# A change to a kernel

A Trainium2 kernel in Tile for eight cores. Each change is traced through the code before it is run; then its result is given, and at the end why.

## The inputs

From the reference program:

~~~python
D_MODEL = 1024
BATCH = 1
SEQ = 512
DEPTH = 2
GRID_W = 64
CTX_LEN = 256
N_MOD = 9
EPS = 1e-6
D_FF = int(round(8 * D_MODEL / 3 / 256)) * 256
HEAD_DIM = 64
GROUP_WIDTH = D_MODEL // 4
MIX_WIDTH = 4 * GROUP_WIDTH
RET_HEADS = GROUP_WIDTH // HEAD_DIM
RET_QK_DIM = HEAD_DIM
RET_V_DIM = HEAD_DIM
RET_CHUNK = 128
RET_THETA = 10000.0
FNET_GROUPS = GROUP_WIDTH // HEAD_DIM
FNET_GROUP_DIM = HEAD_DIM
ATT_Q_HEADS = GROUP_WIDTH // HEAD_DIM
ATT_KV_HEADS = ATT_Q_HEADS // 2
ATT_GROUP = ATT_Q_HEADS // ATT_KV_HEADS
ATT_QBLOCK = 128
ROPE_THETA = 10000.0
GM_GROUPS = GROUP_WIDTH // HEAD_DIM
GM_GROUP_DIM = HEAD_DIM
GM_CHUNK = 128
PROJ_WIDTHS = (RET_HEADS * RET_QK_DIM, RET_HEADS * RET_QK_DIM, RET_HEADS * RET_V_DIM, RET_HEADS * RET_V_DIM,
               FNET_GROUPS * FNET_GROUP_DIM,
               ATT_Q_HEADS * HEAD_DIM, ATT_KV_HEADS * HEAD_DIM, ATT_KV_HEADS * HEAD_DIM,
               GM_GROUPS * GM_GROUP_DIM, GM_GROUPS * GM_GROUP_DIM)
~~~

The reference program's inputs, by name, type and shape, before any split over the cores:

~~~text
x: bfloat16 [1, 512, 1024]
c: bfloat16 [1, 1024]
ctx: bfloat16 [1, 256, 1024]
c_ctx: bfloat16 [1024]
ada_w: bfloat16 [2, 1024, 9216]
ada_b: bfloat16 [2, 9216]
norm_ffn1: bfloat16 [2, 1024]
ffn1_w_gu: bfloat16 [2, 1024, 5632]
ffn1_w_down: bfloat16 [2, 2816, 1024]
norm_mix: bfloat16 [2, 1024]
w_in: bfloat16 [2, 1024, 2304]
ret_log_decay_fwd: bfloat16 [2, 4]
ret_log_decay_bwd: bfloat16 [2, 4]
ret_norm: bfloat16 [2, 256]
att_q_norm: bfloat16 [2, 64]
att_k_norm: bfloat16 [2, 64]
gmlp_norm: bfloat16 [2, 256]
gmlp_w_s: bfloat16 [2, 4, 128, 128]
gmlp_b_s: bfloat16 [2, 4, 128]
w_out: bfloat16 [2, 1024, 1024]
norm_ffn2: bfloat16 [2, 1024]
ffn2_w_gu: bfloat16 [2, 1024, 5632]
ffn2_w_down: bfloat16 [2, 2816, 1024]
final_norm: bfloat16 [1024]
~~~

## The kernel

This version passes the check below. Parts that the changes do not touch are left out, as marked.

~~~python
from collections import deque
import numpy as np
import ml_dtypes
import concourse.bass as bass
import concourse.tile as tile
from concourse import mybir
from concourse.masks import make_identity
F32 = mybir.dt.float32
BF = mybir.dt.bfloat16
ALU = mybir.AluOpType
AF = mybir.ActivationFunctionType
AX = mybir.AxisListType
# ... lines 13 to 38 left out
def _tables():
# ... lines 40 to 56 left out
    kk = np.stack([kc, ks], 1)
    qc = np.concatenate([rc * f(0.125), ac], -1).reshape(6, 128, 128).transpose(1, 0, 2)
    qs = np.concatenate([rs * f(0.125), as_], -1).reshape(6, 128, 128).transpose(1, 0, 2)
    qq = np.stack([np.stack([t[:, [s, 2 + 2 * s, 3 + 2 * s]] for t in (qc, qs)], 1) for s in range(2)])
# ... lines 61 to 65 left out
    for s in range(2):
        sl = slice(256 * s, 256 * s + 256)
        t = np.concatenate([np.cos(ang[:, sl]), np.sin(ang[:, sl])], 1)
        dl.append(t.reshape(4, 128, 512).transpose(1, 0, 2))
        sl = slice(128 * s, 128 * s + 128)
        t = np.concatenate([np.cos(angc[:, sl]), np.sin(angc[:, sl])], 1)
        dc.append(t.reshape(2, 128, 256).transpose(1, 0, 2))
    d = np.arange(64, dtype=np.float64)
    angd = 2 * np.pi * np.outer(d, d) / 64
    cd = np.stack([np.cos(angd) / np.sqrt(512 * 64.0), -np.sin(angd) / np.sqrt(512 * 64.0),
                   np.cos(angd) / np.sqrt(256 * 64.0), -np.sin(angd) / np.sqrt(256 * 64.0)], 1)
    bf = ml_dtypes.bfloat16
    return dict(
        kk=np.ascontiguousarray(kk.reshape(128, 1536), f),
        qq=np.ascontiguousarray(qq.reshape(2, 128, 768), f),
# ... lines 81 to 83 left out
        so=np.stack([np.zeros((128, 1), f), np.full((128, 1), 256, f)]),
    )
def kernel(tc: tile.TileContext, ins: dict, outs: list) -> None:
    from contextlib import ExitStack
    with ExitStack() as es:
        _build(tc, ins, outs, es)
def _build(tc, ins, outs, es):
    nc = tc.nc
    V, S, P, T, Y = nc.vector, nc.scalar, nc.gpsimd, nc.tensor, nc.sync
    tabs = {k: nc.inline_tensor(v, name="tab_" + k) for k, v in _tables().items()}
    cst = es.enter_context(tc.sbuf_pool(name="cst", bufs=1))
    wts = es.enter_context(tc.sbuf_pool(name="wts", bufs=1))
    wk = es.enter_context(tc.sbuf_pool(name="wk", bufs=2))
    psp = es.enter_context(tc.psum_pool(name="psp", bufs=1))
    def bank(tag="mm", bufs=5, dt=F32, n=512):
        return psp.tile([128, n], dt, name="ps_" + tag, tag=tag, bufs=bufs)
    def small(dt=F32, n=512):
        return bank("sm", 3, dt, n)
    pid = Y.partition_id()
    hd = pid // 2
    sd = pid % 2
    pid_v = V.partition_id()
    sd_v = pid_v % 2
    sd_t = T.partition_id() % 2
    xt = wk.tile([128, 4, 128], BF, name="xt", tag="xt", bufs=1)
# ... lines 109 to 114 stand in the diff
    so = cst.tile([128, 1], F32, name="so")
    S.dma_start(out=rowsA[2:10, :], in_=ins["c"][0].rearrange("(k p) -> k p", p=128))
    S.dma_start(out=rowsA[10:18, :], in_=ins["c_ctx"].rearrange("(k p) -> k p", p=128))
    S.dma_start(out=rowsA[0:2, :], in_=ins["norm_ffn1"][:, :])
    S.dma_start(out=ct[:], in_=ins["ctx"][0].rearrange("(t p) d -> p t d", p=128))
    for j, nm in enumerate(("ret_log_decay_fwd", "ret_log_decay_bwd")):
        S.dma_start(out=lgb[:, 2 * j : 2 * j + 2], in_=ins[nm].rearrange("l a -> a l").broadcast_to([128, 2]))
    S.dma_start(out=xt[:], in_=ins["x"][0].rearrange("(t p) d -> p t d", p=128))
    loads = deque()
    loaded = set()
    issued = []
    def pace(dma, after):
        if after is not None:
            tc.add_manual_dep(dma.ins, after.ins.name, mybir.DependencyInfo(mybir.DependencyClass.Sync, mybir.DependencyReason.DATA), reason="paced load")
    def pump(after=None):
        key, us, fn = loads.popleft()
        dma = fn()
        if after is not None:
            pace(dma, after)
        if us >= 0.1:
            ahead = us
            for prev, cost in reversed(issued):
                ahead += cost
                if ahead > WINDOW[0] and len(issued) > 5:
                    pace(dma, prev)
                    break
            issued.append((dma, us))
        if all(k != key for k, _, _ in loads):
            loaded.add(key)
    def need(*keys):
        for key in keys:
            while key not in loaded:
                pump()
    def mm(out, lhsT, rhs, start, stop):
        T.matmul(out, lhsT=lhsT, rhs=rhs, start=start, stop=stop)
    def later(key, us, out, in_):
        loads.append((key, us, lambda: Y.dma_start(out=out, in_=in_)))
    ada = {}
    def ada_own(i):
        ada[i] = wk.tile([128, 8, 128], BF, name=f"ada_{i}", tag=f"recL{i}", bufs=1)
        src = ins["ada_w"][0].rearrange("(k p) f -> p k f", p=128)
        later(f"ada_{i}", 1.4, ada[i][:], src[:, :, bass.ds(pid * 128 + 1024 * i, 128)])
    wgu, wdn = {}, {}
    def load_ffn(l, w):
        gu = ins[f"ffn{w}_w_gu"][l].rearrange("(k p) f -> p k f", p=128)
        dn = ins[f"ffn{w}_w_down"][l]
        key = f"gu{l}{w}"
        def tile_first(ab, k0, cell):
            def go():
                if (l, w) not in wgu:
                    wgu[l, w] = wts.tile([128, 2, 8, FC], BF, name=f"wgu{l}{w}", tag="wgu", bufs=2)
                return Y.dma_start(out=wgu[l, w][:, ab, k0 : k0 + 4], in_=gu[:, k0 : k0 + 4, bass.ds(pid * FC + D_FF * ab, FC)])
            return go
        for ab in range(2):
            for k0 in (0, 4):
                loads.append((key, 1.1, tile_first(ab, k0, None)))
        def dn_a():
            wdn[l, w] = wts.tile([128, 3, 1024], BF, name=f"wdn{l}{w}", tag="wdn", bufs=2)
            return Y.dma_start(out=wdn[l, w][:, 0:2, :], in_=dn[0:256].rearrange("(k p) f -> p k f", p=128))
        loads.append((f"dn{l}{w}", 1.6, dn_a))
        loads.append((f"dn{l}{w}", 0.6, lambda: Y.dma_start(out=wdn[l, w][0:96, 2, :], in_=dn[256:352])))
    adaf = {0: [None] * 3, 1: [None] * 3}
    def load_ada(l):
        src = ins["ada_w"][l].rearrange("(k p) f -> p k f", p=128)
        def piece(j, k0):
            def go():
                if l == 0 and j == 2:
                    t = wk.tile([128, 4, 384], BF, name=f"adaf{l}{j}", tag="smrl" if k0 else "pTl", bufs=1)
                else:
                    t = wts.tile([128, 4, 384], BF, name=f"adaf{l}{j}", tag="adaf", bufs=4)
                if k0 == 0:
                    adaf[l][j] = []
                adaf[l][j].append(t)
                return Y.dma_start(out=t[:], in_=src[:, k0 : k0 + 4, bass.ds(pid * 1152 + 384 * j, 384)])
            return go
        for j in range(3):
            for k0 in (0, 4):
                loads.append((f"adaf{l}{j}", 1.2, piece(j, k0)))
    win_k, win_q, wout = {}, {}, {}
    def load_win(l):
        wi = ins["w_in"][l].rearrange("(k p) f -> p k f", p=128)
        kv = pid // 4
# ... lines 197 to 199 left out
        for key, d, tag, n, off in ((f"wink{l}", win_k, "wink", 320, offs), (f"winq{l}", win_q, "winq", 512, offq)):
            def go(j, o, d=d, tag=tag, n=n):
                def f():
                    if j == 0:
                        d[l] = wts.tile([128, 8, n], BF, name=f"{tag}{l}", tag=tag)
                    return Y.dma_start(out=d[l][:, :, 64 * j : 64 * j + 64], in_=wi[:, :, bass.ds(o, 64)])
                return f
            for j, o in enumerate(off):
                loads.append((key, 0.73, go(j, o)))
    def load_wout(l):
        w = wts.tile([128, 4, 2, 128], BF, name=f"wout{l}", tag=f"wout{l}")
        src = ins["w_out"][l].rearrange("(g h p) d -> g p h d", g=4, p=64)
        for j, (top, bot) in enumerate(((0, 3), (1, 2))):
            later(f"wout{l}", 0.37, w[0:64, :, j, :], src[top])
            later(f"wout{l}", 0.37, w[64:128, :, j, :], src[bot])
        wout[l] = w
    def load_rows():
        for l in range(2):
            later("rowsB", 0.05, rowsB[9 * l : 9 * l + 9, :], ins["ada_b"][l : l + 1, bass.ds(pid * 1152, 1152)].rearrange("a (j p) -> (a j) p", p=128))
        later("rowsB", 0.05, rowsB[18:20, :], ins["norm_mix"][:, :])
# ... lines 220 to 236 stand in the diff
    V.tensor_copy(out=idb[:], in_=idf[:])
    ones = cst.tile([128, 1], BF, name="ones")
# ... lines 239 to 251 stand in the diff
            inc = cc.remote_dma_broadcast_einops(dst, src, remote_sem=cc.sems[0], repeat=pat)
            cc.wait_inc(cc.sems[0], inc, acquire=[dst])
    def alltoall(dst, src, stream):
        with tc.collective(replica_groups=GROUPS, shared_outs=[dst], sems=1, stream=stream) as cc:
            inc = cc.remote_dma_broadcast_einops(dst, src, remote_sem=cc.sems[0], rearrange="R p S f -> S p R f")
            cc.wait_inc(cc.sems[0], inc, acquire=[dst])
    rp = small(BF, 1024)
    T.transpose(rp[:, 0:32], rowsA[:], idb[0:32, 0:32])
# ... lines 260 to 270 stand in the diff
        G1[l] = cst.tile([128, 3, 2], F32, name=f"g1{l}")
        gate[l] = cst.tile([128, 3, 2], F32, name=f"gate{l}")
        shb[l] = cst.tile([128, 3, 8, 2], BF, name=f"shb{l}")
    g1first = cst.tile([128, 2], F32, name="g1first")
    shfirst = cst.tile([128, 8, 2], BF, name="shfirst")
    def ada_first(i):
        if f"ada_{i}" not in loaded:
            pump()
        ps = small()
        for k in range(8):
# ... lines 281 to 291 stand in the diff
        for j in range(9):
            need(f"adaf{l}{j // 3}")
            for k in range(8):
                mm(ps[:, 2 * j : 2 * j + 2], lhsT=adaf[l][j // 3][k // 4][:, k % 4, 128 * (j % 3) : 128 * (j % 3) + 128], rhs=cs[:, :, k], start=(k == 0), stop=(k == 7))
            if j % 3 == 2 and j < 8:
                yield
        am = wk.tile([128, 9, 2], F32, name="am", tag="am", bufs=1)
        V.tensor_tensor(
            out=am[:], in0=ps[:, 0:18].rearrange("p (a b) -> p a b", b=2),
            in1=rTB[:, 9 * l : 9 * l + 9].unsqueeze(2).broadcast_to([128, 9, 2]), op=ALU.add,
        )
        ag = wk.tile([128, 8, 18], F32, name="ag", tag="ag", bufs=1)
        gather(ag[:], am[:].rearrange("p a b -> p (a b)"), "A")
        yield
        gv = ag[:].rearrange("p r (j c) -> p (r j) c", c=2)
        V.tensor_copy(out=mod[l][:].unsqueeze(2), in_=gv.rearrange("p (i k) c -> p i k c", k=8)[:, :, bass.ds(pid_v, 1), :])
        V.tensor_copy(out=shb[l][:], in_=gv.rearrange("p (w g) c -> p w g c", w=3)[:, :, 0:8, :])
        for w, col in ((0, None), (1, 18), (2, 20)):
            nrm = rTA[:, l : l + 1] if w == 0 else rTB[:, col + l : col + l + 1]
            V.tensor_scalar(out=G1[l][:, w, :], in0=mod[l][:, 3 * w + 1, :], scalar1=1.0, scalar2=nrm, op0=ALU.add, op1=ALU.mult)
            V.tensor_scalar(out=gate[l][:, w, :], in0=mod[l][:, 3 * w + 2, :], scalar1=(1.0 if w == 1 else 0.5), scalar2=None, op0=ALU.mult)
    cond = {"C": 1, "L0": 0, "L1": 0}
    h = {c: cst.tile([128, 256], F32, name="h" + c) for c in ("C", "L0", "L1")}
    def load_h(c, src):
        tp = small(BF, 1024)
        for j in range(2):
            T.transpose(tp[:, j * 128 : j * 128 + 128], src[:, j, :], idb[:])
        V.tensor_copy(out=h[c][:], in_=tp[:, 0:256])
# ... lines 320 to 322 left out
    NGF = {"C": ngf[:, 0], "L0": ngf[:, 1], "L1": ngf[:, 2]}
    NG = {"C": ngb[:, 0], "L0": ngb[:, 1], "L1": ngb[:, 2]}
    rtok = cst.tile([128, 3, 2], F32, name="rtok")
    CI = {"C": 0, "L0": 1, "L1": 2}
    sqs, nns = {}, {}
    def pay_a(c, g1):
        n = wk.tile([128, NW], F32, name="nn", tag="nn" + c, bufs=1)
        sq = wk.tile([128, 256], BF, name="sq", tag="sq")
        S.activation(out=sq[:], in_=h[c][:], func=AF.Square)
        last = V.tensor_scalar(out=n[:].bitcast(BF)[:, 0:256], in0=h[c][:], scalar1=g1, scalar2=None, op0=ALU.mult)
        sqs[c], nns[c] = sq, n
        return last
    def sumsq(c, dst):
        ps = small()
        for j in range(2):
            mm(ps[:, j : j + 1], lhsT=sqs[c][:, j * 128 : j * 128 + 128], rhs=ones[:], start=True, stop=True)
        V.tensor_copy(out=dst, in_=ps[:, 0:2])
# ... lines 340 to 346 left out
        V.tensor_reduce(out=tot[:], in_=NGF[c][:, :, 128:130].rearrange("p r j -> p j r"), axis=AX.X, op=ALU.add)
        rstd(tot[:], 2, 1.0 / 1024, dst)
    def rms(c):
        rms_total(c, rtok[:, CI[c], :])
    biasf = {}
    def bias_ffn(l, w, sh):
        need(f"gu{l}{w}")
        ps = small()
        b = cst.tile([128, 3, 2, 2], F32, name=f"bias{l}{w}", tag="biasf", bufs=2)
        for m in range(3):
            sz = FSZ[m]
            for ab in range(2):
                o = 4 * m + 2 * ab
                for k in range(8):
                    mm(ps[0:sz, o : o + 2], lhsT=wgu[l, w][:, ab, k, 128 * m : 128 * m + sz], rhs=sh[:, k, :], start=(k == 0), stop=(k == 7))
        V.tensor_copy(out=b[:, 0:2].rearrange("p a b c -> p (a b c)"), in_=ps[:, 0:8])
        V.tensor_copy(out=b[0:96, 2].rearrange("p b c -> p (b c)"), in_=ps[0:96, 8:12])
        biasf[l, w] = b
    bmk = cst.tile([128, 2, 320], F32, name="bmk")
    bmq = cst.tile([128, 2, 512], F32, name="bmq")
    def bias_mix(l):
        for cn in range(2):
# ... lines 369 to 442 left out
        ps = small()
        for r in range(8):
            mm(ps[:, 0:256], lhsT=idb[:], rhs=recs[c][:, r, :], start=(r == 0), stop=(r == 7))
        V.scalar_tensor_tensor(out=h[c][:], in0=ps[:, 0:256], scalar=gate[l][:, wi, cond[c] : cond[c] + 1], in1=h[c][:], op0=ALU.mult, op1=ALU.add)
# ... lines 447 to 449 left out
    kk = cst.tile([128, 2, 6, 128], F32, name="kk")
    qq = cst.tile([128, 2, 3, 128], F32, name="qq")
# ... lines 452 to 454 left out
    gn = cst.tile([128, 4, 2, 64], BF, name="gn")
# ... lines 456 to 470 left out
        V.tensor_copy(out=rTB[:], in_=tp[:, 0:32])
    LW = 640
    gmask = {}
    def decay_masks():
        scratch = wk.tile([128, 3, LW], F32, name="it", tag="mgl", bufs=1)
        it = scratch[:, 2].bitcast(mybir.dt.int32)
        P.iota(it, pattern=[[1, LW]], base=-384, channel_multiplier=-1)
        V.tensor_copy(out=lgf[:, 0:4], in_=lgb[:])
        V.tensor_scalar(out=lgf[:, 4:6], in0=lgb[:, 2:4], scalar1=-1.0, scalar2=None, op0=ALU.mult)
        sh = wk.tile([128, 4], F32, name="sh", tag="sh", bufs=1)
        V.tensor_copy(out=sh[:, 0:1], in_=so[:])
        V.tensor_scalar(out=sh[:, 1:2], in0=so[:], scalar1=0.5, scalar2=None, op0=ALU.mult)
        V.tensor_scalar(out=sh[:, 2:3], in0=so[:], scalar1=256.0, scalar2=None, op0=ALU.add)
        V.tensor_scalar(out=sh[:, 3:4], in0=so[:], scalar1=-1.0, scalar2=512.0, op0=ALU.mult, op1=ALU.add)
        V.tensor_scalar(out=lgf[:, 6:8], in0=lgf[:, 0:2], scalar1=sh[:, 2:3], scalar2=None, op0=ALU.mult)
        V.tensor_scalar(out=lgf[:, 8:10], in0=lgf[:, 2:4], scalar1=sh[:, 3:4], scalar2=None, op0=ALU.mult)
# ... lines 487 to 490 left out
        def both(src, n, off, dsts):
            pn = scratch
            eq = wk.tile([128, LW], BF, name="deq", tag="deq", bufs=1)
            V.tensor_scalar(out=pn[:, 0, 0:n], in0=src, scalar1=off, scalar2=0.0, op0=ALU.add, op1=ALU.max)
            V.tensor_scalar(out=pn[:, 1, 0:n], in0=src, scalar1=off, scalar2=0.0, op0=ALU.add, op1=ALU.min)
            aa = []
            for l, dst in dsts:
                a = wk.tile([128, LW], F32, name="dma", tag="on", bufs=1) if l == 0 else wk.tile([128, LW], F32, name="dmz", tag="qa", bufs=1)
                S.mul(out=a[:, 0:n], in_=pn[:, 0, 0:n], mul=lgf[:, l : l + 1])
                aa.append(a)
            V.tensor_scalar(out=eq[:, 0:n], in0=src, scalar1=off, scalar2=0.0, op0=ALU.add, op1=ALU.is_equal)
            for (l, dst), a in zip(dsts, aa):
                V.scalar_tensor_tensor(out=a[:, 0:n], in0=pn[:, 1, 0:n], scalar=lgf[:, 4 + l : 5 + l], in1=a[:, 0:n], op0=ALU.mult, op1=ALU.add)
                S.activation(out=dst, in_=a[:, 0:n], func=AF.Exp)
            for (l, dst), a in zip(dsts, aa):
                V.tensor_tensor(out=dst, in0=dst, in1=eq[:, 0:n], op=ALU.add)
        both(it, LW, sh[:, 0:1], [(l, gmask["l", l][:]) for l in range(2)])
        yield
        both(it[:, 256:512], 256, sh[:, 1:2], [(0, gmask["c", 0][:])])
        for l in range(2):
            b = wk.tile([128, 2, 384], F32, name="dmb", tag="on", bufs=1)
            S.activation(out=b[:, 0], in_=it[:, 256:640], func=AF.Exp, scale=lgf[:, l : l + 1], bias=lgf[:, 6 + l : 7 + l])
            S.activation(out=b[:, 1], in_=it[:, 256:640], func=AF.Exp, scale=lgf[:, 4 + l : 5 + l], bias=lgf[:, 8 + l : 9 + l])
            V.tensor_tensor(out=gmask["x", l][:], in0=b[:, 0], in1=b[:, 1], op=ALU.add)
        yield
    def spatial_T():
        need("wsr")
        for ll in range(2):
            tp = small(BF, 1024)
            T.transpose(tp[:, 0:128], wsr[:, ll, :], idb[:])
            V.tensor_copy(out=wsT[:, ll, :], in_=tp[:, 0:128])
    kg = cst.tile([128, 2, 6, 64], F32, name="kg")
    qg = cst.tile([128, 2, 3, 64], F32, name="qg")
    def gains(l):
        need("gn", "kk", "qq")
        for out, tab, a, n in ((kg, kk, 1, 6), (qg, qq, 0, 3)):
            g = gn[:, a, l, :]
            P.tensor_tensor(out=out[:, 0], in0=tab[:, 0, :, 64:128], in1=g.unsqueeze(1).broadcast_to([128, n, 64]), op=ALU.mult)
            for u in range(2):
                P.tensor_tensor(
# ... lines 531 to 549 stand in the diff
        for t in range(nt):
            V.scalar_tensor_tensor(out=lo[:, t], in0=src[:, t], scalar=r[:, t : t + 1], in1=hi[:, t], op0=ALU.mult, op1=ALU.subtract)
    def touch(func):
        S.activation(out=junk1[:], in_=mhalf[:, 0:1], func=func)
    junk1 = cst.tile([128, 1], F32, name="junk1")
    def att_rms(srcs):
        q = wk.tile([128, 2], F32, name="arq", tag="arq")
# ... lines 557 to 568 stand in the diff
        ncol = 256 if (l == 1 and ci == 0) else 320
        ps = []
        for t in range(2):
            ps.append(bank())
            for k in range(8):
                mm(ps[t][:, 0:ncol], lhsT=ng[:, k, 128 * t : 128 * t + 128], rhs=win_k[l][:, k, 0:ncol], start=(k == 0), stop=(k == 7))
            yield
# ... lines 576 to 589 stand in the diff
        for t in range(2):
            T.transpose(tp[:, 128 * t : 128 * t + 128], kb[:, t, 0:128], idb[:])
            T.transpose(tp[0:64, 256 + 128 * t : 384 + 128 * t], kb[:, t, 128:192], idb[:])
        S.copy(out=KA[ci][:], in_=tp[:, 0:256])
        V.tensor_copy(out=KR[ci][:], in_=tp[0:64, 256:512])
    mixed = {}
    def mix_own(l, lat):
        need("qq", "dft", f"winq{l}")
        nt = 2 if lat else 1
        nq = 128 * nt
        cn = 0 if lat else 1
        tag = "l" if lat else "c"
        own = wk.tile([128, 2], F32, name="own", tag="own")
        if lat:
            V.tensor_copy(out=own[:].unsqueeze(1), in_=rtok[:, bass.ds(sd_v + 1, 1), :])
        else:
            V.tensor_copy(out=own[:, 0:1], in_=rtok[:, 0, bass.ds(sd_v, 1)])
        qf = wk.tile([128, nt, 512], F32, name="qf", tag="on" if lat else "onc", bufs=1)
        sg = wk.tile([128, 2, 64], F32, name="sg", tag="sg")
        gu = wk.tile([128, nt, 320], F32, name="gu", tag="qa" if lat else "qac", bufs=1)
        pq = []
        yield 0
        for t in range(nt):
            pq.append(bank())
            for k in range(8):
                if lat:
                    lhsT = ngb[:, bass.ds(sd_t + 1, 1), k, 128 * t : 128 * t + 128].rearrange("p a t -> p (a t)")
                else:
                    lhsT = ngb[:, 0, k, bass.ds(sd_t * 128, 128)]
                mm(pq[t][:], lhsT=lhsT, rhs=win_q[l][:, k, :], start=(k == 0), stop=(k == 7))
# ... lines 620 to 629 stand in the diff
                split(at, r, qb[:, :, 0:64], qb[:, :, 192:256], nt)
# ... lines 631 to 637 stand in the diff
            for t in range(nt):
# ... lines 639 to 644 stand in the diff
        gmv = wk.tile([128, 2, 2], F32, name="gmv", tag="gmv")
        for t in range(nt):
            V.bn_stats(out=gst[:, t, :], in_=gu[:, t, 64:320])
# ... lines 648 to 658 stand in the diff
        pe_ = wk.tile([128, nt, 768 if lat else 256], BF, name="pe", tag="pe" + tag, bufs=1)
        dg = wk.tile([128, 2, 128], BF, name="dg", tag="dg")
        for t in range(nt):
            groups = [(0, [0])] + ([(256, [1, 2])] if lat else [])
            sc, mx = [], wk.tile([128, 4], F32, name="mx", tag="mx")
            for gi, (off, cis) in enumerate(groups):
                ps = bank()
                for j, ci in enumerate(cis):
                    o = ps[:, 256 * j : 256 * j + 256]
                    mm(o, lhsT=qT[:, 0, 128 * t : 128 * t + 128], rhs=KA[ci][:], start=True, stop=False)
                    mm(o, lhsT=qT[64:128, 1, 128 * t : 128 * t + 128], rhs=KA[ci][64:128, :], start=False, stop=True)
                V.tensor_reduce(out=mx[:, gi : gi + 1], in_=ps[:, 0 : 256 * len(cis)], axis=AX.X, op=ALU.max)
                sc.append((off, 256 * len(cis), ps))
            if lat:
                V.tensor_scalar(out=mx[:, 2:3], in0=mx[:, 0:1], scalar1=mx[:, 1:2], scalar2=-0.125, op0=ALU.max, op1=ALU.mult)
            else:
                V.tensor_scalar(out=mx[:, 2:3], in0=mx[:, 0:1], scalar1=-0.125, scalar2=None, op0=ALU.mult)
            sm = wk.tile([128, 4], F32, name="smx", tag="smx")
            for gi, (off, n, ps) in enumerate(sc):
                S.activation(out=pe_[:, t, off : off + n], in_=ps[:, 0:n], func=AF.Exp, scale=0.125, bias=mx[:, 2:3], accum_out=sm[:, gi : gi + 1])
            sc_sm = sm
            mixed["sm", t] = sc_sm
        cis = [1, 2] if lat else [0]
        tab = dftl if lat else dftc
        ps = bank()
        for j, ci in enumerate(cis):
            for t in range(2):
# ... lines 686 to 693 stand in the diff
            for t in range(2):
                if ci == 0:
                    m = gmask["x" if lat else "c", l][:, 128 - 128 * t : 128 - 128 * t + nq]
                else:
# ... lines 698 to 712 stand in the diff
        for t in range(nt):
            for i, (ci, kt) in enumerate(keys):
                mm(ps[:, 64 * t : 64 * t + 64], lhsT=sm_r[:, i, 128 * t : 128 * t + 128], rhs=VT[ci][:, kt, 0:64], start=(i == 0), stop=(i == nk - 1))
        rst = wk.tile([128, 2, 6], F32, name="rst", tag="rst")
        rmv = wk.tile([128, 2, 2], F32, name="rmv", tag="rmv")
        for t in range(nt):
            V.bn_stats(out=rst[:, t, :], in_=ps[:, 64 * t : 64 * t + 64])
        for t in range(nt):
            V.bn_aggr(out=rmv[:, t, :], in_=rst[:, t, :])
        rr = rstd(rmv[:, 0:nt, 1], nt, 1.0)
        pT = wk.tile([128, 6 if lat else 2, nq], BF, name="pT", tag="pT" + tag, bufs=1)
        for i0 in range(0, nk, 2):
            pp = bank()
            for i in range(2):
                for t in range(nt):
                    mm(pp[:, nq * i + 128 * t : nq * i + 128 * t + 128], lhsT=pe_[:, t, 128 * (i0 + i) : 128 * (i0 + i) + 128], rhs=dg[:, t, :], start=True, stop=True)
            src = pp[:, 0 : 2 * nq].rearrange("p (a b) -> p a b", a=2)
            if i0 == 2:
                V.tensor_copy(out=pT[:, i0 : i0 + 2, 0:nq], in_=src)
            else:
                S.copy(out=pT[:, i0 : i0 + 2, 0:nq], in_=src)
        ro = wk.tile([128, 2, 64], F32, name="ro", tag="ro")
        for t in range(nt):
            V.tensor_scalar(out=ro[:, t, :], in0=ps[:, 64 * t : 64 * t + 64], scalar1=rmv[:, t, 0:1], scalar2=rr[:, t : t + 1], op0=ALU.subtract, op1=ALU.mult)
        V.tensor_tensor(out=oa[:, 0:nt, 0:64], in0=ro[:, 0:nt], in1=sg[:, 0:nt], op=ALU.mult)
        pay_ = wk.tile([128, 2, nq], BF, name="pay" + tag, tag="pay" + tag, bufs=1)
        ps = bank()
        cdo = 0 if lat else 2
        mm(ps[0:64, 0:nq], lhsT=cd[:, cdo, :], rhs=fa[:, 0:nq], start=True, stop=False)
        mm(ps[0:64, 0:nq], lhsT=cd[:, cdo + 1, :], rhs=fa[:, nq : 2 * nq], start=False, stop=True)
        yield 1
        for i, (ci, kt) in enumerate(keys):
            mm(ps[64:128, 0:nq], lhsT=VT[ci][:, kt, 64:128], rhs=pT[:, i, 0:nq], start=(i == 0), stop=(i == nk - 1))
        S.copy(out=pay_[:, 1, :], in_=ps[:, 0:nq])
        tp = small(BF, 1024)
        for t in range(nt):
            T.transpose(tp[:, 128 * t : 128 * t + 128], oa[:, t, :], idb[:])
        V.tensor_copy(out=pay_[:, 0, :], in_=tp[:, 0:nq])
        all_ = wk.tile([128, 8, 2 * nq], BF, name="mg" + tag, tag="mgl" if lat else "recC", bufs=1)
        gather(all_[:], pay_[:].rearrange("p a b -> p (a b)"), "M" + tag)
        mixed[tag] = all_
    def mix_out(l, c):
        all_ = mixed["c" if c == "C" else "l"]
        need(f"wout{l}")
        ps = bank()
        nq, halves = (128, (0, 1)) if c == "C" else (256, (CI[c] - 1,))
# ... lines 759 to 764 left out
        V.scalar_tensor_tensor(out=h[c][:], in0=ps[:, 0:256], scalar=gate[l][:, 1, cond[c] : cond[c] + 1], in1=h[c][:], op0=ALU.mult, op1=ALU.add)
    def run(g):
        for _ in g:
            pass
    class Fill:
        def __init__(self, *gens):
            self.gens = deque(gens)
        def step(self, n=1):
            while n > 0 and self.gens:
                got = next(self.gens[0], self)
                if got is self:
                    self.gens.popleft()
                else:
                    n -= 1
        def step1(self):
            if next(self.gens[0], self) is self:
                self.gens.popleft()
        def all(self):
            while self.gens:
                self.step()
    def weave(g, fill):
        for n in g:
            fill.step(1 if n is None else n)
    def one(f, *a):
        f(*a)
        yield
# ... lines 791 to 803 stand in the diff
        need("gu01")
        load_win(0)
        mixer_loads_a()
        mixer_loads_b()
        load_ffn(0, 2)
        load_wout(0)
        load_ada(1)
        load_ffn(1, 1)
        load_win(1)
        load_wout(1)
        load_ffn(1, 2)
        mk = decay_masks()
        next(mk)
        rms("C")
        need("adaf02")
        u = Fill(up("C", 0, 1, lambda: bias_ffn(0, 1, shfirst[:])))
        u.step(3)
        rms("L0")
        u.all()
        need("winq0")
        u = Fill(up("L0", 0, 1))
        u.step(3)
        rms("L1")
        rows_b()
        u.all()
        run(down("C", 0, 1))
        touch(AF.Exp)
# ... lines 831 to 837 stand in the diff
        u = Fill(up("L1", 0, 1))
        u.step(2)
        a0.step(2)
        need("dn02")
        u.step(2)
        a0.all()
# ... lines 844 to 849 stand in the diff
        d.step(2)
        pay_b("C")
        d.all()
        need("adaf11")
        bm = Fill(bias_mix(0))
        bm.step(1)
        fin("L0", 0, 1)
        pay_a("L0", g1_of("L0", 0, 1))
        bm.step(1)
        pay_b("L0")
        bm.step(1)
        rms("C")
        fin("L1", 0, 1)
        pay_a("L1", g1_of("L1", 0, 1))
        bm.all()
# ... lines 865 to 909 stand in the diff
        f = Fill(up("C", 0, 2), down("C", 0, 2))
        f.step(3)
        for c in ("L0", "L1"):
            mix_out(0, c)
            pay_a(c, g1_of(c, 0, 2))
            f.step(1)
            pay_b(c)
        f.step(1)
        rms("L0")
        f.all()
        bias_ffn(1, 1, shb[1][:, 0])
        u = Fill(up("L0", 0, 2))
        u.step(3)
        rms("L1")
        u.all()
        u = Fill(up("L1", 0, 2))
        u.step(1)
        fin("C", 0, 2)
        pay_a("C", g1_of("C", 1, 0))
        u.step(2)
        pay_b("C")
        u.all()
        need("dn11", "wout1")
        run(down("L0", 0, 2))
        rms("C")
        f = Fill(up("C", 1, 1), down("C", 1, 1))
        run(down("L1", 0, 2))
        need("dn12")
        f.step(3)
        fin("L0", 0, 2)
        pay_a("L0", g1_of("L0", 1, 0))
        f.step(1)
        pay_b("L0")
        f.step(1)
        fin("L1", 0, 2)
        pay_a("L1", g1_of("L1", 1, 0))
        f.step(1)
        pay_b("L1")
        f.step(2)
        rms("L0")
        f.all()
        u = Fill(up("L0", 1, 1))
        u.step(4)
        rms("L1")
        u.all()
        u = Fill(up("L1", 1, 1))
        u.step(1)
        fin("C", 1, 1)
        pay_a("C", g1_of("C", 1, 1))
        u.step(2)
        pay_b("C")
        u.all()
        run(down("L0", 1, 1))
        run(down("L1", 1, 1))
        rms("C")
        bm = Fill(bias_mix(1))
        bm.step(1)
        fin("L0", 1, 1)
        pay_a("L0", g1_of("L0", 1, 1))
        bm.step(1)
        pay_b("L0")
        bm.all()
        fin("L1", 1, 1)
        pay_a("L1", g1_of("L1", 1, 1))
        k = Fill(kv_a("C", 1))
        k.step(1)
        pay_b("L1")
        k.all()
        rms("L0")
        bias_ffn(1, 2, shb[1][:, 2])
        k0 = Fill(kv_a("L0", 1))
        k0.step(2)
# ... lines 982 to 996 stand in the diff
            mix_out(1, c)
            pay_a(c, g1_of(c, 1, 2))
            pay_b(c)
        rms("L0")
        u = Fill(up("L0", 1, 2))
        u.step(3)
        rms("L1")
        u.all()
        run(up("L1", 1, 2))
        run(down("L0", 1, 2))
        run(down("L1", 1, 2))
        for i, c in enumerate(("L0", "L1")):
# ... lines 1009 to 1012 left out
            V.tensor_scalar(out=n[:], in0=h[c][:], scalar1=rTB[:, 22:23], scalar2=None, op0=ALU.mult)
            tp = small()
            for t in range(2):
                T.transpose(tp[:, 128 * t : 128 * t + 128], n[:, 128 * t : 128 * t + 128], idf[:])
# ... lines 1017 to 1020 left out
        for i, c in enumerate(("L0", "L1")):
# ... lines 1022 to 1024 left out
            for t in range(2):
                fo = wk.tile([128, 8, 128], BF, name="fout", tag="ft")
                src = og[:, :, 128 * t : 128 * t + 128]
                if t == 0:
                    V.tensor_scalar(out=fo[:], in0=src, scalar1=rf[:, 0:1], scalar2=None, op0=ALU.mult)
                else:
                    S.mul(out=fo[:], in_=src, mul=rf[:, 1:2])
# ... lines 1032 to 1035 left out
~~~

## The check

Each version is built for the chip and then run in the instruction-level simulator with its race detector on. The run must end, and the outputs must be finite and agree with the reference within bounds. A version can fail by a data race, a semaphore race, a deadlock, NaN or inf, wrong values, a read of memory that it has not written, or a refusal by the build. The simulator fills memory that was never written with NaN and refuses most reads of bytes that still belong to an earlier tile. Tile gives a tile its slot at its first write; tiles of one tag take their slots in the order in which the code first writes them, while other ready work may be reordered; a deadlock over slots is found when the kernel is built.

## Change 1, to the kernel above

~~~diff
--- before.py
+++ after.py
@@ -109,6 +109,7 @@
     ct = wk.tile([128, 2, 128], BF, name="ct", tag="ct", bufs=1)
     rowsA = cst.tile([32, 128], BF, name="rowsA")
     rowsB = cst.tile([32, 128], BF, name="rowsB")
+    rowsC = cst.tile([2, 128], BF, name="rowsC")
     V.memset(rowsA[:], 0.0)
     V.memset(rowsB[:], 0.0)
     lgb = cst.tile([128, 4], BF, name="lgb")
@@ -220,17 +221,17 @@
         later("rowsB", 0.05, rowsB[20:22, :], ins["norm_ffn2"][:, :])
         later("rowsB", 0.05, rowsB[22:23, :], ins["final_norm"].rearrange("(a p) -> a p", a=1))
         later("rowsB", 0.05, rowsB[23:25, :], ins["gmlp_b_s"].rearrange("l a p -> (l a) p"))
-    later("ada_b", 0.05, rowsA[18:20, :], ins["ada_b"][0].rearrange("(i c) -> i c", c=1024)[0:2, bass.ds(pid * 128, 128)])
+    later("ada_b", 0.05, rowsC[:], ins["ada_b"][0].rearrange("(i c) -> i c", c=1024)[0:2, bass.ds(pid * 128, 128)])
     ada_own(1)
+    load_ffn(0, 1)
+    for _ in range(4):
+        pump()
+    tail = [loads.pop() for _ in range(2)]
+    ada_own(0)
     later("so", 0.06, so[:], tabs["so"][bass.ds(sd, 1)].rearrange("a p f -> (a p) f"))
-    load_ffn(0, 1)
-    tail = [loads.pop() for _ in range(4)]
-    ada_own(0)
     loads.extend(reversed(tail))
     load_rows()
     load_ada(0)
-    for _ in range(6):
-        pump()
     idf = cst.tile([128, 128], F32, name="idf")
     make_identity(nc, idf[:])
     idb = cst.tile([128, 128], BF, name="idb")
@@ -239,13 +240,14 @@
     V.memset(ones[:], 1.0)
     mhalf = cst.tile([128, 8], F32, name="mhalf")
     V.memset(mhalf[:], -0.5)
+    pows = []
     def rstd(x, n, scale, out=None):
         m = wk.tile([128, 8], F32, name="rs_m", tag="rs_m", bufs=4)
         if out is None:
             r = wk.tile([128, 8], F32, name="rs_r", tag="rs_r", bufs=6)
             out = r[:, 0:n]
         V.tensor_scalar(out=m[:, 0:n], in0=x, scalar1=scale, scalar2=EPS, op0=ALU.mult, op1=ALU.add)
-        P.tensor_tensor(out=out, in0=m[:, 0:n], in1=mhalf[:, 0:n], op=ALU.pow)
+        pows.append(P.tensor_tensor(out=out, in0=m[:, 0:n], in1=mhalf[:, 0:n], op=ALU.pow))
         return out
     def gather(dst, src, stream, pat="R p f -> S p R f"):
         with tc.collective(replica_groups=GROUPS, shared_outs=[dst], sems=1, stream=stream) as cc:
@@ -260,11 +262,15 @@
     rTA = cst.tile([128, 32], F32, name="rTA")
     V.tensor_copy(out=rTA[:], in_=rp[:, 0:32])
     rTB = cst.tile([128, 32], F32, name="rTB")
+    rTC = cst.tile([128, 2], F32, name="rTC")
     cs = cst.tile([128, 2, 8], BF, name="cs")
     th = wk.tile([128, 16], F32, name="cth", tag="cth", bufs=1)
     S.activation(out=th[:], in_=rTA[:, 2:18], func=AF.Tanh, scale=0.5)
     V.tensor_scalar(out=th[:], in0=th[:], scalar1=1.0, scalar2=0.5, op0=ALU.add, op1=ALU.mult)
     V.tensor_tensor(out=cs[:].rearrange("p a b -> p (a b)"), in0=th[:], in1=rTA[:, 2:18], op=ALU.mult)
+    rq = small(BF, 1024)
+    T.transpose(rq[:, 0:2], rowsC[:], idb[0:2, 0:2])
+    V.tensor_copy(out=rTC[:], in_=rq[:, 0:2])
     mod, G1, gate, shb = {}, {}, {}, {}
     for l in range(2):
         mod[l] = cst.tile([128, 9, 2], F32, name=f"mod{l}")
@@ -281,11 +287,11 @@
             mm(ps[:, 0:2], lhsT=ada[i][:, k, :], rhs=cs[:, :, k], start=(k == 0), stop=(k == 7))
         if i == 1:
             m1 = wk.tile([128, 2], F32, name="m1", tag="m1")
-            V.tensor_scalar(out=m1[:], in0=ps[:, 0:2], scalar1=rTA[:, 19:20], scalar2=1.0, op0=ALU.add, op1=ALU.add)
+            V.tensor_scalar(out=m1[:], in0=ps[:, 0:2], scalar1=rTC[:, 1:2], scalar2=1.0, op0=ALU.add, op1=ALU.add)
             V.tensor_scalar(out=g1first[:], in0=m1[:], scalar1=rTA[:, 0:1], scalar2=None, op0=ALU.mult)
         else:
             m0 = wk.tile([128, 2], BF, name="m0", tag="m0")
-            V.tensor_scalar(out=m0[:], in0=ps[:, 0:2], scalar1=rTA[:, 18:19], scalar2=None, op0=ALU.add)
+            V.tensor_scalar(out=m0[:], in0=ps[:, 0:2], scalar1=rTC[:, 0:1], scalar2=None, op0=ALU.add)
             gather(shfirst[:], m0[:], "A")
     def do_ada(l):
         ps = small()
@@ -531,19 +537,23 @@
                     out=out[:, 1, :, 32 * u : 32 * u + 32], in0=tab[:, 1, :, 64 + 32 * u : 96 + 32 * u],
                     in1=g[:, 32 - 32 * u : 64 - 32 * u].unsqueeze(1).broadcast_to([128, n, 32]), op=ALU.mult,
                 )
-    def rope(src, tab, gtab, nt, out_r):
+    def rope(src, tab, gtab, nt, out_r, hook):
         t1 = wk.tile([128, 2, 128], F32, name="rp1", tag="rp1")
         t2 = wk.tile([128, 2, 128], F32, name="rp2", tag="rp2")
         for eng, o, cos, sin in ((V, 64, gtab[0], gtab[1]), (P, 0, tab[0][:, :, 0:64], tab[1][:, :, 0:64])):
-            eng.tensor_tensor(out=t1[:, 0:nt, o : o + 64], in0=src[:, :, o : o + 64], in1=cos, op=ALU.mult)
+            first = eng.tensor_tensor(out=t1[:, 0:nt, o : o + 64], in0=src[:, :, o : o + 64], in1=cos, op=ALU.mult)
+            if not o:
+                pace(first, pows[-1])
             for u in range(2):
                 d, e = 32 * u, 32 - 32 * u
                 eng.tensor_tensor(out=t2[:, 0:nt, o + d : o + d + 32], in0=src[:, :, o + e : o + e + 32], in1=sin[:, :, d : d + 32], op=ALU.mult)
+                if o and u == 0:
+                    r = hook()
             if o:
                 V.tensor_tensor(out=t1[:, 0:nt, 64:128], in0=t1[:, 0:nt, 64:128], in1=t2[:, 0:nt, 64:128], op=ALU.add)
             else:
                 P.tensor_tensor(out=out_r, in0=t1[:, 0:nt, 0:64], in1=t2[:, 0:nt, 0:64], op=ALU.add)
-        return t1[:, 0:nt, 64:128]
+        return t1[:, 0:nt, 64:128], r
     def split(src, r, hi, lo, nt):
         for t in range(nt):
             V.tensor_scalar(out=hi[:, t], in0=src[:, t], scalar1=r[:, t : t + 1], scalar2=None, op0=ALU.mult)
@@ -557,12 +567,12 @@
         for t, src in enumerate(srcs):
             junk = wk.tile([128, 64], BF, name="ar", tag="ar")
             S.activation(out=junk[:], in_=src, func=AF.Square, accum_out=q[:, t : t + 1])
-        return rstd(q[:, 0 : len(srcs)], len(srcs), 1.0 / 64)
+        return lambda: rstd(q[:, 0 : len(srcs)], len(srcs), 1.0 / 64)
     VT = [cst.tile([128, 2, 192], BF, name=f"VT{i}") for i in range(3)]
     KA = [cst.tile([128, 256], BF, name=f"KA{i}") for i in range(3)]
     KR = [cst.tile([64, 256], BF, name=f"KR{i}") for i in range(3)]
     kbs = {}
-    def kv_a(c, l):
+    def kv_a(c, l, late=False):
         need("gn", "kk", f"wink{l}")
         ci, ng = CI[c], NG[c]
         kf = wk.tile([128, 2, 128], F32, name="kf", tag="kf")
@@ -576,14 +586,20 @@
         cn = cond[c]
         for t in range(2):
             V.scalar_tensor_tensor(out=kf[:, t], in0=ps[t][:, 0:128], scalar=rtok[:, ci, t : t + 1], in1=bmk[:, cn, 0:128], op0=ALU.mult, op1=ALU.add)
-        r = att_rms([kf[:, t, 64:128] for t in range(2)])
+        hook = att_rms([kf[:, t, 64:128] for t in range(2)])
         kb = wk.tile([128, 2, 192], BF, name="kb", tag="kb")
+        kbs[c] = kb
         sl = slice(2 * ci, 2 * ci + 2)
-        at = rope(kf[:], [kk[:, a, sl, :] for a in range(2)], [kg[:, a, sl, :] for a in range(2)], 2, kb[:, :, 128:192])
+        at, r = rope(kf[:], [kk[:, a, sl, :] for a in range(2)], [kg[:, a, sl, :] for a in range(2)], 2, kb[:, :, 128:192], hook)
+        def values():
+            for t in range(2):
+                V.scalar_tensor_tensor(out=VT[ci][:, t, 0 : ncol - 128], in0=ps[t][:, 128:ncol], scalar=rtok[:, ci, t : t + 1], in1=bmk[:, cn, 128:ncol], op0=ALU.mult, op1=ALU.add)
+        if not late:
+            values()
         split(at, r, kb[:, :, 64:128], kb[:, :, 0:64], 2)
-        for t in range(2):
-            V.scalar_tensor_tensor(out=VT[ci][:, t, 0 : ncol - 128], in0=ps[t][:, 128:ncol], scalar=rtok[:, ci, t : t + 1], in1=bmk[:, cn, 128:ncol], op0=ALU.mult, op1=ALU.add)
-        kbs[c] = kb
+        if late:
+            yield
+            values()
     def kv_b(c):
         ci, kb = CI[c], kbs[c]
         tp = small(BF, 1024)
@@ -620,10 +636,10 @@
             yield 0
         for t in range(nt):
             V.scalar_tensor_tensor(out=qf[:, t, 0:128], in0=pq[t][:, 0:128], scalar=own[:, t : t + 1], in1=bmq[:, cn, 0:128], op0=ALU.mult, op1=ALU.add)
-        r = att_rms([qf[:, t, 64:128] for t in range(nt)])
+        hook = att_rms([qf[:, t, 64:128] for t in range(nt)])
         qb = wk.tile([128, nt, 256], BF, name="qb", tag="qb" + tag, bufs=1)
         sl = slice(1, 3) if lat else slice(0, 1)
-        at = rope(qf[:, :, 0:128], [qq[:, a, sl, :] for a in range(2)], [qg[:, a, sl, :] for a in range(2)], nt, qb[:, :, 128:192])
+        at, r = rope(qf[:, :, 0:128], [qq[:, a, sl, :] for a in range(2)], [qg[:, a, sl, :] for a in range(2)], nt, qb[:, :, 128:192], hook)
         for t in range(nt):
             V.scalar_tensor_tensor(out=qf[:, t, 128:512], in0=pq[t][:, 128:512], scalar=own[:, t : t + 1], in1=bmq[:, cn, 128:512], op0=ALU.mult, op1=ALU.add)
             if t == 0:
@@ -631,7 +647,6 @@
         S.copy(out=qb[:, :, 64:128], in_=qb[:, :, 0:64])
         S.activation(out=sg[:, 0:nt], in_=qf[:, 0:nt, 128:192], func=AF.Tanh, scale=0.5)
         S.activation(out=gu[:, 0:nt], in_=qf[:, 0:nt, 192:512], func=AF.Gelu_apprx_tanh)
-        touch(AF.Exp)
         yield 4
         tp = small(BF, 1024)
         for a in range(2):
@@ -639,6 +654,7 @@
                 T.transpose(tp[:, nq * a + 128 * t : nq * a + 128 * t + 128], qb[:, t, 128 * a : 128 * a + 128], idb[:])
         qT = wk.tile([128, 2, nq], BF, name="qT", tag="qT" + tag, bufs=1)
         V.tensor_copy(out=qT[:, :, 0:nq], in_=tp[:, 0 : 2 * nq].rearrange("p (a b) -> p a b", a=2))
+        yield 0
         V.scalar_tensor_tensor(out=sg[:, 0:nt], in0=sg[:, 0:nt], scalar=1.0, in1=qf[:, 0:nt, 128:192], op0=ALU.add, op1=ALU.mult)
         V.scalar_tensor_tensor(out=sg[:, 0:nt], in0=sg[:, 0:nt], scalar=0.5, in1=gn[:, 2, l, :].unsqueeze(1).broadcast_to([128, nt, 64]), op0=ALU.mult, op1=ALU.mult)
         gst = wk.tile([128, 2, 6], F32, name="gst", tag="gst")
@@ -648,11 +664,6 @@
         for t in range(nt):
             V.bn_aggr(out=gmv[:, t, :], in_=gst[:, t, :])
         gr = rstd(gmv[:, 0:nt, 1], nt, 1.0)
-        vn = wk.tile([128, 2, 64], F32, name="vn", tag="vn")
-        vb = wk.tile([128, 2, 64], BF, name="vb", tag="vb")
-        for t in range(nt):
-            V.tensor_scalar(out=vn[:, t, :], in0=gu[:, t, 64:128], scalar1=gmv[:, t, 0:1], scalar2=gr[:, t : t + 1], op0=ALU.subtract, op1=ALU.mult)
-        V.tensor_tensor(out=vb[:, 0:nt], in0=vn[:, 0:nt], in1=gn[:, 3, l, :].unsqueeze(1).broadcast_to([128, nt, 64]), op=ALU.mult)
         yield 1
         keys = [(0, 0), (0, 1)] + ([(1, 0), (1, 1), (2, 0), (2, 1)] if lat else [])
         nk = len(keys)
@@ -686,8 +697,17 @@
                 mm(ps[0:64, 0 : 2 * nq], lhsT=VT[ci][:, t, 128:192], rhs=tab[:, 2 * j + t, :], start=(j == 0 and t == 0), stop=(j == len(cis) - 1 and t == 1))
         fa = wk.tile([64, 2 * nq], BF, name="fa", tag="fa" + tag, bufs=1)
         S.copy(out=fa[:, 0 : 2 * nq], in_=ps[0:64, 0 : 2 * nq])
+        def normalizers():
+            for t in range(nt):
+                sm = mixed["sm", t]
+                if lat:
+                    V.tensor_tensor(out=sm[:, 0:1], in0=sm[:, 0:1], in1=sm[:, 1:2], op=ALU.add)
+                V.reciprocal(out=sm[:, 2:3], in_=sm[:, 0:1])
+                V.tensor_scalar(out=dg[:, t, :], in0=idb[:], scalar1=sm[:, 2:3], scalar2=None, op0=ALU.mult)
         sm_r = wk.tile([128, 6 if lat else 2, nq], BF, name="smr", tag="smr" + tag, bufs=1)
         for ci in range(nk // 2):
+            if ci == 1:
+                normalizers()
             ps = bank()
             for t in range(2):
                 mm(ps[:, nq * t : nq * t + nq], lhsT=KR[ci][:, 128 * t : 128 * t + 128], rhs=qT[0:64, 1, 0:nq], start=True, stop=True)
@@ -698,15 +718,16 @@
                     kt = 2 * (ci - 1) + t
                     m = gmask["l", l][:, 384 - 128 * kt : 384 - 128 * kt + nq]
                 V.tensor_tensor(out=sm_r[:, 2 * ci + t, 0:nq], in0=ps[:, nq * t : nq * t + nq], in1=m, op=ALU.mult)
+        if not lat:
+            normalizers()
+        vn = wk.tile([128, 2, 64], F32, name="vn", tag="vn")
+        vb = wk.tile([128, 2, 64], BF, name="vb", tag="vb")
+        for t in range(nt):
+            V.tensor_scalar(out=vn[:, t, :], in0=gu[:, t, 64:128], scalar1=gmv[:, t, 0:1], scalar2=gr[:, t : t + 1], op0=ALU.subtract, op1=ALU.mult)
+        V.tensor_tensor(out=vb[:, 0:nt], in0=vn[:, 0:nt], in1=gn[:, 3, l, :].unsqueeze(1).broadcast_to([128, nt, 64]), op=ALU.mult)
         oa = wk.tile([128, 2, 128], BF, name="oa", tag="oa")
         ps = small()
         mm(ps[:, 0 : 64 * nt], lhsT=wsT[:, l, :], rhs=vb[:, 0:nt].rearrange("p a b -> p (a b)"), start=True, stop=True)
-        for t in range(nt):
-            sm = mixed["sm", t]
-            if lat:
-                V.tensor_tensor(out=sm[:, 0:1], in0=sm[:, 0:1], in1=sm[:, 1:2], op=ALU.add)
-            V.reciprocal(out=sm[:, 2:3], in_=sm[:, 0:1])
-            V.tensor_scalar(out=dg[:, t, :], in0=idb[:], scalar1=sm[:, 2:3], scalar2=None, op0=ALU.mult)
         V.scalar_tensor_tensor(out=oa[:, 0:nt, 64:128], in0=ps[:, 0 : 64 * nt].rearrange("p (a b) -> p a b", b=64), scalar=rTB[:, 23 + l : 24 + l], in1=gu[:, 0:nt, 0:64], op0=ALU.add, op1=ALU.mult)
         yield 2
         ps = small()
@@ -791,13 +812,15 @@
     def order():
         load_h("C", ct[:])
         ada_first(1)
-        pump(pay_a("C", g1first[:, 1:2]))
+        pc = pay_a("C", g1first[:, 1:2])
         pay_b("C")
-        pump()
+        pump(pc)
+        pump(pc)
         load_h("L0", xt[:, 0:2])
         load_h("L1", xt[:, 2:4])
         pay_a("L0", g1first[:, 0:1])
         pay_a("L1", g1first[:, 0:1])
+        pump(pc)
         ada_first(0)
         pay_b("L0")
         pay_b("L1")
@@ -831,7 +854,6 @@
         need("dft")
         run(mk)
         touch(AF.Silu)
-        gains(0)
         a0 = Fill(do_ada(0))
         a0.step(1)
         WINDOW[0] = 3.0
@@ -844,6 +866,7 @@
         u.all()
         need("wout0")
         run(down("L0", 0, 1))
+        gains(0)
         fin("C", 0, 1)
         pay_a("C", g1_of("C", 0, 1))
         d = Fill(down("L1", 0, 1))
@@ -865,45 +888,52 @@
         pay_b("L1")
         spatial_T()
         run(kv_a("C", 0))
-        oc = Fill(mix_own(0, False))
+        rms("L0")
+        oc = mix_own(0, False)
+        next(oc, None)
+        next(oc, None)
+        k0 = Fill(kv_a("L0", 0))
+        k0.step(2)
         touch(AF.Gelu_apprx_tanh)
-        oc.step1()
-        oc.step1()
+        next(oc, None)
+        kv_b("C")
+        touch(AF.Exp)
+        rms("L1")
+        k0.all()
+        k1 = Fill(kv_a("L1", 0, True))
+        k1.step(2)
+        next(oc, None)
+        kv_b("L0")
+        k1.step(1)
+        need("gu11")
+        ol = mix_own(0, True)
+        next(ol)
+        next(ol)
+        kv_b("L1")
+        next(ol)
+        next(oc, None)
+        next(oc, None)
+        touch(AF.Gelu_apprx_tanh)
+        next(ol)
+        touch(AF.Exp)
+        k1.all()
         a1 = do_ada(1)
         next(a1)
-        rms("L0")
-        oc.step1()
-        kv_b("C")
-        k0 = Fill(kv_a("L0", 0))
-        k0.step(2)
-        rms("L1")
-        k0.all()
-        oc.step1()
-        run(kv_a("L1", 0))
-        need("gu11")
-        oc.step1()
-        ol = mix_own(0, True)
-        next(ol)
-        next(ol)
-        kv_b("L0")
-        next(ol)
-        touch(AF.Gelu_apprx_tanh)
-        next(ol)
-        oc.step1()
-        kv_b("L1")
-        next(ol)
-        oc.all()
-        gains(1)
+        bias_ffn(0, 2, shb[0][:, 2])
+        next(ol)
+        next(oc, None)
         next(a1)
         next(ol)
+        next(ol)
+        next(oc, None)
         need("wink1", "winq1")
         next(a1)
-        bias_ffn(0, 2, shb[0][:, 2])
+        gains(1)
+        next(ol)
         mix_out(0, "C")
         pay_a("C", g1_of("C", 0, 2))
-        next(ol)
+        run(ol)
         pay_b("C")
-        run(ol)
         touch(AF.Silu)
         run(a1)
         rms("C")
@@ -982,15 +1012,18 @@
         rms("L1")
         k0.all()
         kv_b("C")
+        k1 = Fill(kv_a("L1", 1, True))
+        k1.step(3)
         ol = mix_own(1, True)
-        run(kv_a("L1", 1))
         next(ol)
         next(ol)
         kv_b("L0")
         next(ol)
+        kv_b("L1")
         touch(AF.Gelu_apprx_tanh)
         next(ol)
-        kv_b("L1")
+        touch(AF.Exp)
+        k1.all()
         run(ol)
         touch(AF.Silu)
         for c in ("L0", "L1"):
~~~

### Trace

**Step 1. The diff, hunk by hunk.**
- (a) New `rowsC` [2,128] BF in `cst`.
- (b) `ada_b` goes to `rowsC`. `load_ffn(0, 1)` and four pumps move ahead of `ada_own(0)` and `later("so", ...)`. `tail` takes 2 entries, and the block of six pumps is removed.
- (c) `rstd` appends its `pow` to `pows`.
- (d) `rTC` is filled from a transpose of `rowsC` through a "sm" bank. `ada_first` reads `rTC` columns 1 and 0.
- (e) `rope` takes a `hook` that emits the pow, and the Pool half is paced on `pows[-1]`.
- (f) `kv_a(late)`: `kbs[c]` is set earlier, and the writes of `VT` may come after an extra yield, which holds two "mm" banks longer.
- (g) `mix_own`: a new `yield 0`, `vn`/`vb` later, the `dg` work in `normalizers()`, and `touch(AF.Exp)` moved out.
- (h) `order()`: three `pump(pc)` calls, `gains(0)` later, and the mixer steps of layers 0 and 1 reordered.

**Step 2. `rowsC`, `rTC`.** The DMA fills all of [2,128], so the lack of a memset leaves nothing unwritten. `T.transpose(rq[:, 0:2], rowsC[:], idb[0:2, 0:2])` has input [2,128] and output [128,2]. The output is two bf16 elements filling one aligned word; the Trainium skill's PSUM page says such pairs land at their own addresses. `ada_b` is the first deque entry and is pumped first, before the transpose. `rTC[:, 1:2]` serves i=1 and `rTC[:, 0:1]` serves i=0, matching the old columns 19 and 18. This is sound.

**Step 3. The load queue before the change.** Entries: `ada_b`, `ada_1`, `so`, then gu×4, dn×2. `tail` pops four (gu, gu, dn, dn), `ada_0` is appended, and the tail returns. Six pumps issue `ada_b, ada_1, so, gu, gu, ada_0`. Thus `so` was issued at setup without anyone asking for it by key.

**Step 4. The load queue after the change.** Entries: `ada_b`, `ada_1`, gu×4, dn_a, dn_b. Four pumps issue `ada_b, ada_1, gu, gu`. What remains is gu, gu, dn_a, dn_b; `tail` pops the two dn. `ada_0` and then `so` are appended, then the dn pair, the rows and adaf0. The front of the queue is now: gu, gu, `ada_0`, `so`, dn_a, dn_b, ...

**Step 5. Pumps in `order()`.** `ada_first(1)` tests `if f"ada_{i}" not in loaded`; `ada_1` is loaded, so no pump. The two `pump(pc)` calls after `pay_b("C")` issue gu and gu, which puts `gu01` into `loaded`. The third `pump(pc)` issues `ada_0`. `ada_first(0)` finds `ada_0` loaded and pumps nothing. `need("gu01")` finds its key loaded and its `while` body never runs. `so` is at the front of the deque, not issued.

**Step 6. Who reads `so` next?** After `need("gu01")` come `load_win(0)`, `mixer_loads_a()`, `mixer_loads_b()`, `load_ffn(0, 2)` and so on. The printed loaders only append. The bodies of the mixer loaders and of `pay_b` are left out, and nothing printed shows a pump inside them. Then:

`mk = decay_masks()` / `next(mk)`

The body runs up to its first yield, and has `V.tensor_copy(out=sh[:, 0:1], in_=so[:])`, then three more reads of `so[:]`. It contains no `need("so")` ahead of these reads. The left-out lines 487 to 490 come after them.

**Step 7. Is there another writer of `so`?** `so = cst.tile([128, 1], F32, name="so")` is never memset in printed code. Its write is the lambda queued by `later("so", ...)`. The first printed call after `next(mk)` that forces further pumping is `need("adaf02")`, which issues `so` only after its readers were traced. Tile derives read-after-write dependencies from tracing order, so the VectorE reads have no producer; the later DMA even becomes a write after those reads. Since a slot comes with the first write, the tile has no written bytes at that point. The four copies read memory that was never written. `sh[:, 0:1]` feeds `both(it, LW, sh[:, 0:1], ...)`, which builds `gmask`, so the value is really used.

**Step 8. `rope` and its pace.** The loop handles VectorE (o=64) first; at u=0 `r = hook()` emits the pow on Pool. Then Pool's o=0 half is traced and `pace(first, pows[-1])` makes it wait for an earlier instruction. The edge points backwards, so there is no cycle. `r` is bound before `return`.

**Step 9. "mm" banks, 5 slots, layer 0.** `oc` takes 1, `k0` 2 (three held); `next(oc)` frees one and `k0.all()` frees two. `k1.step(2)` takes 2, and `k1.step(1)` stops at the late yield still holding them. `ol` takes `pq` for t=0 and 1: four held. `oc`'s score, Fourier and retention banks then rotate through the fifth, each freed by its own exp, copy or multiply. `next(ol)` frees two and `k1.all()` two. Later `oc` holds one while `ol` uses four score banks; the next bank waits on exp for t=0. No cycle.

**Step 10. `kb`, `VT`, `mixed["sm", t]`.** `kb` has 2 slots: the C tile is freed by `kv_b("C")` before L1's first write in `k1.step(1)`. `split` for L1 precedes the late yield, so `kv_b("L1")` reads written bytes. `VT` for L1 is written in `k1.all()`, before `ol`'s attention segment. `mixed["sm", t]` is set and consumed within one segment for each generator, so `oc` and `ol` do not mix. Closed.

**Step 11. `need("gu11")` now precedes `next(a1)`.** It issues adaf12, whose slots (tag "adaf", 4) come from adaf10 after `a1`'s first matmuls. The sync-queue DMA must wait, but the TensorE work up to `next(a1)` needs only adaf10, adaf11 and gu02, already issued ahead of it. `gains(0)` still precedes `kv_a("C", 0)`. No cycle appears.

**Step 12. Weighing.** The bank, slot and pacing questions close. The read of `so` before its load is traced does not depend on timing: the pump count leaves `so` at the front of the queue on every build. It is also met early. The forecast is a read of never-written memory at `decay_masks`. Only an unseen pump in left-out lines would spare it.

Verdict before the run: it reads memory that it has not written, or goes out of bounds (chance of passing: 5 in 100).

### Result

The version read memory that it had not written, or went out of bounds.

~~~text
concourse.bass_interp.WorkerFailure: Worker process crashed during simulation: 1 (exit code 1), 2 (exit code 1), 3 (exit code 1), 4 (exit code 1), 5 (exit code 1), 6 (exit code 1), 7 (exit code 1), 8 (exit code 1)
Worker 1 raised RuntimeError: Attempt to read data for sbuf tensor so_120 (id: 12) accessed memory that's uninitialized
(The other workers' errors are in this exception's `raised`, and on stderr.)
~~~

## Trying a fix

Steps 4 to 7 found this fault. The message's `so_120` is the [128, 1] tile `so`, which `decay_masks()` reads while its queued load is unissued. A repair must put `need("so")` before those reads; inside the generator it stays with its reader and does not depend on pump counts.

~~~diff
--- before.py
+++ after.py
@@ -479,4 +479,5 @@
     gmask = {}
     def decay_masks():
+        need("so")
         scratch = wk.tile([128, 3, LW], F32, name="it", tag="mgl", bufs=1)
         it = scratch[:, 2].bitcast(mybir.dt.int32)
~~~

At `next(mk)` the key `so` is at the front of the queue, so `need("so")` pumps one unpaced DMA, and the VectorE reads that follow wait for it. No new tile, bank or slot is taken, and the later loads keep their order. The remaining risk is a second fault in the reordered mixer, such as the early `need("gu11")` or the banks held by the late `values()`; the counts in the trace close for both. Chance of passing: 85 in 100.

The patched version passed the check.

The run confirms the cause: with `need("so")` at the top of `decay_masks()`, the version passes the build and the simulator; the patched version was not run on a chip. The patch cures the fault and gives up no line of the change. That `so` is at the front at `next(mk)` rests also on left-out bodies, such as that of `pay_b`. No other printed place needs mending; no run tested any hunk alone. The try's "must" is too strict: a fourth pump ahead of `next(mk)`, or `so` queued earlier so that the existing pumps reach it, would also put the load before its reads.

## Why change 1 failed

The deciding rule comes from the code and Tile's dependency tracking: in straight code, and without a manual dependency, Tile makes a read wait for a write of its tile only if that write is traced before it. Before the change `so` was third in the deque, so the six setup pumps had issued it before `decay_masks()` was traced.

A chip would be harmed too (not run): nothing makes VectorE wait for the load, so leftover bytes would serve as the offsets that build `gmask`.

The trace in hindsight. The forecast was right, by the true cause. Steps 4 and 5 decided it: four setup pumps and three later ones are seven, and `so` is the eighth entry in the order of issue. Step 6 named the readers.

Step 7 says "The four copies read memory"; there is one `tensor_copy` and three `tensor_scalar` instructions. Step 11's list is wrong too: from `need("gu11")` up to the end of `next(a1)`, the printed matmuls take `win_q[0]`, the `dft` tables and adaf10 from the queued loads named in print, while adaf11 and gu02 serve matmuls traced after it. Its conclusion stands, since all of these are issued ahead of adaf12.

Steps 5 and 6 could not see `pay_b` and the mixer loaders; the message settles that no hidden pump loaded `so` in time. The conclusions of steps 8 to 11, on pacing, banks, slots and load order, are borne out by the pass of the patched version, which keeps those lines; that pass is of the build and the simulator only.

To carry over. When a change reorders a queue of deferred loads or alters how many are pumped, count the pumps up to each tile's first read, and check that a `need` with that tile's own key stands before any read that the count does not cover.
